# A change to a kernel

A Trainium2 kernel in raw Bass. Each change is traced through the code before it is run; then its result is given, and at the end why.

## The inputs

From the reference program:

~~~python
D_MODEL = 1024
BATCH = 1
SEQ = 512
DEPTH = 2
CTX_LEN = 256
GRID_W = 64
N_EVEN = (DEPTH + 1) // 2
N_ODD = DEPTH // 2
EPS = 1e-6
D_FOURIER = D_MODEL // 2
N_FOURIER_GROUPS = 4
FOURIER_GROUP_DIM = D_FOURIER // N_FOURIER_GROUPS
D_HYENA = D_MODEL // 2
HYENA_EMB_DIM = 33
HYENA_BANDS = (HYENA_EMB_DIM - 1) // 2
HYENA_FILTER_WIDTH = 64
HYENA_TARGET = 1e-2
HYENA_FAST_DECAY_PCT = 0.3
HYENA_SLOW_DECAY_PCT = 1.5
HYENA_MIN_DECAY = math.log(HYENA_TARGET) / HYENA_FAST_DECAY_PCT
HYENA_MAX_DECAY = math.log(HYENA_TARGET) / HYENA_SLOW_DECAY_PCT
MLA_HEADS = 16
Q_LORA_RANK = 256
KV_LORA_RANK = 128
QK_NOPE_DIM = 64
QK_ROPE_DIM = 32
V_HEAD_DIM = 64
QK_HEAD_DIM = QK_NOPE_DIM + QK_ROPE_DIM
ROPE_THETA = 10000.0
Q_BLOCK = 128
D_FF = 2816
N_MEM = 256
DA_HEADS = 4
DA_HEAD_DIM = 64
DA_V_DIM = 2 * DA_HEAD_DIM
DA_WIDTH = DA_HEADS * DA_V_DIM
HG_HEADS = 4
HG_DK = 128
HG_DV = 128
HG_WIDTH = HG_HEADS * HG_DV
HG_CHUNK = 64
HG_MIN_FORGET = 1e-20
MX_HEADS = 4
CONV_W = 3
def setup_inputs(seed=0):
    out = dict(first_inputs(seed))
    for name, value in second_inputs(seed + 1).items():
        if name != "x":
            out[name + "_2"] = value
    return out
def setup_inputs(seed=0):
    import zlib
    import numpy as np
    out = dict(_drawn_inputs(seed))
    spreads = {}
    factors = {'ctx': 3.252,
     'norm1': 7.996,
     'norm2': 33.733,
     'b_mod': 3.244,
     'ffn_conv_b': 64.0,
     'hy_conv_b': 8.0,
     'hy_filt_b1': 8.0,
     'hy_filt_b2': 8.0,
     'hy_filt_b3': 8.0,
     'hy_freq': 8.0,
     'mla_q_a_norm': 63.108,
     'mla_kv_a_norm': 64.0,
     'mla_q_norm': 58.258,
     'mla_k_norm': 64.0,
     'da_lambda_2': 3.129,
     'da_norm_g_2': 33.149,
     'hg_lb_fwd_2': 8.0,
     'hg_lb_bwd_2': 8.0,
     'hg_norm_g_2': 29.293,
     'conv_b_2': 6.651,
     'mem_2': 4.727,
     'w_mem_kv_2': 4.661}
    for name, (base, spread) in spreads.items():
        noise = np.random.default_rng([zlib.crc32(name.encode()), seed]).standard_normal(out[name].shape)
        drawn = base * np.exp(spread * noise) if base else spread * noise
        out[name] = __import__('jax').numpy.asarray(drawn.astype(out[name].dtype))
    for name, factor in factors.items():
        out[name] = (out[name] * factor).astype(out[name].dtype)
    return out
~~~

## The kernel

This version passes the check below. Parts that the changes do not touch are left out, as marked.

~~~python
import math
from contextlib import ExitStack
from functools import partial
import numpy as np
import concourse.bass as bass
from concourse import mybir
ALU = mybir.AluOpType
ACT = mybir.ActivationFunctionType
AX = mybir.AxisListType.X
F32 = mybir.dt.float32
F32R = mybir.dt.float32r
I32 = mybir.dt.int32
U8 = mybir.dt.uint8
D = 1024
S = 512
# ... lines 16 to 19 left out
LN_EPS = 1e-5
# ... lines 21 to 44 left out
    def up(self, *key):
        self.n += 1
        if key:
            assert Steps.counted or key not in self.value, key
            self.value[key] = self.n
        return self.sem, 1
    def at(self, *key):
        if not Steps.counted:
            return self.sem, self.value.get(key, 0)
        return self.sem, self.value[key]
    def now(self):
        return self.sem, self.n
# ... lines 57 to 67 left out
class Banks:
# ... lines 69 to 74 left out
    def take(self, *key):
        b = next(x for x in self.turn if x not in self.kept)
        self.turn.remove(b)
        self.turn.append(b)
        self.former[key], self.holder[b] = self.holder[b], key
        self.place[key] = b
        return b
# ... lines 82 to 89 left out
    def emptied(self, key, steps, *name):
        up = steps.up(*name)
        self.empty[key] = (steps.sem, steps.n)
        return up
    def free(self, *key):
        before = self.former[key]
        if before is None:
            return None, 0
        return self.empty[before] if Steps.counted else (None, 0)
# ... lines 99 to 106 left out
    def wait_ge(self, sem, value):
        if value > self.met.get(id(sem), 0):
            self.met[id(sem)] = value
            self.e.wait_ge(sem, value)
# ... lines 111 to 120 left out
        self.reciprocal, self.memset, self.copy_predicated = e.reciprocal, e.memset, e.copy_predicated
# ... lines 122 to 130 left out
class Ring:
# ... lines 132 to 137 left out
    def raw(self, src, n, parts=128):
# ... lines 139 to 142 left out
    def ask(self, upto):
        while self.asked < min(upto, len(self.splits)):
            src, n = self.splits[self.asked]
# ... lines 146 to 152 left out
        at = self.beside.setdefault(self.n, [])
        if name not in at:
            at.append(name)
    def ap(self, r):
        src, parts, n = self.order[r]
# ... lines 158 to 161 left out
        up = steps.up(*name)
# ... lines 163 to 169 left out
        self.last, self.kt = units[-1][0], units[-1][2]
# ... lines 171 to 175 left out
        for src, n, k0, k1 in srcs:
# ... lines 177 to 180 left out
    def rows(self, src, n0, n1, kt, per=8, k0=0, kind="n"):
# ... lines 182 to 197 left out
def program(nc, dr, out):
    ctx = ExitStack()
    with ctx:
# ... lines 201 to 204 left out
        X = sb("X", [128, 8, S])
# ... lines 206 to 213 left out
        ident = sb("ident", [128, 128])
        ones = sb("ones", [128, 128])
        masks = sb("masks", [128, 5 * 128], U8)
        T = sb("T", [128, NT, 512])
# ... lines 218 to 221 left out
        AR = nc.alloc_sbuf_tensor_at("AR", [128, ARENA], F32, offset=base)
# ... lines 223 to 225 left out
        PS = [ctx.enter_context(nc.psum_tensor(f"ps{i}", [128, 512], F32)) for i in range(8)]
        bank = Banks()
# ... lines 228 to 232 left out
        split, mod, nm, lin, filt, four = (works[x] for x in ("split", "mod", "norm", "lin", "filt", "four"))
# ... lines 234 to 238 left out
        def ps(*key):
            return PS[bank.place[key]]
        def col(name, i, parts=128):
            return pv[0:parts, PCOLS[name] + i:PCOLS[name] + i + 1]
# ... lines 243 to 304 left out
        def rest_to(pool, upto):
            while ring.rest <= min(upto, len(ring.splits) - 1):
# ... lines 307 to 311 left out
                pool.tensor_tensor(WL[:, p % SPLITS, 0:n], ring.ap(r), WH[:, p % SPLITS, 0:n],
                                   ALU.subtract).then_inc(*ring.frees(r, split.g, "low", p))
        def pair_pe(pe, L, ins, pair):
# ... lines 315 to 320 left out
            for k in range(pair[0].kt):
                c = slice(k * 128, k * 128 + 128)
                for g, streams, bs, p in opened:
# ... lines 324 to 326 left out
                    for i, (get, N, ready) in enumerate(streams):
                        o = PS[bs[i]][:, 0:N]
                        xh, xl = get(k)
                        if k == 0:
                            pe.wait_ge(*bank.free(L.name, g.key, i))
                        for done in ready(k):
                            pe.wait_ge(*done)
# ... lines 334 to 338 left out
        def unit_pe(pe, L, g, unit, streams, bs, order=None):
# ... lines 340 to 343 left out
            for k in order:
                c = slice((k - k0) * 128, (k - k0) * 128 + 128)
                high, low = WH[:, p % SPLITS, c], WL[:, p % SPLITS, c]
                first, last = k0 == 0 and k == order[0], k1 == g.kt and k == order[-1]
                for i, (get, N, ready) in enumerate(streams):
                    o = PS[bs[i]][:, 0:N]
                    xh, xl = get(k)
                    if first:
                        pe.wait_ge(*bank.free(L.name, g.key, i))
                    for done in ready(k):
                        pe.wait_ge(*done)
# ... lines 355 to 373 left out
        def token_tiles_pe(pe, L, g, ready):
            bs = [bank.take(L.name, g.key, t) for t in range(4)]
            bank.kept.update(bs)
            for p, k0, k1 in g.units:
                assert ring.next() == p
                pe.wait_ge(*split.g.at("low", p))
                for k in range(k0, k1):
                    c = slice((k - k0) * 512, (k - k0) * 512 + 512)
                    high, low = WH[:, p % SPLITS, c], WL[:, p % SPLITS, c]
                    for done in ready(k):
                        pe.wait_ge(*done)
                    xh, xl = hx(k)
                    for t in range(4):
                        tt = slice(t * 128, t * 128 + 128)
                        if k == 0:
                            pe.wait_ge(*bank.free(L.name, g.key, t))
# ... lines 390 to 402 left out
        def rows_pe(pe, c):
            b = bank.take("mod", c)
            pe.wait_ge(*bank.free("mod", c))
# ... lines 406 to 433 left out
        def adaln_pe(pe, chunks):
            def turned(c):
                b = bank.take("mod_t", c)
                pe.wait_ge(*bank.free("mod_t", c))
# ... lines 438 to 460 left out
        def some_pe(pe, c0, n):
            b = bank.take("mod_n", c0)
            pe.wait_ge(*bank.free("mod_n", c0))
# ... lines 464 to 468 left out
        def some_a(act, c0, n, waits=()):
            for done in waits:
                act.wait_ge(*done)
# ... lines 472 to 482 left out
        def first_sums_a(act, name, src, N, r):
            for k in range(8):
                if k >= 4:
                    act.wait_ge(*nm.v.at("first", name, k - 4 if k > 4 else 1))
                act.activation(T[:, 2 + k % 4 if k else r, 0:N], src(k), ACT.Square).then_inc(*nm.a.up("square", name, k))
        def first_sums_v(dve, name, N, r):
            dve.wait_ge(*nm.a.at("square", name, 0))
            for k in range(1, 8):
                dve.wait_ge(*nm.a.at("square", name, k))
                dve.wait_ge(*nm.v.now())
                dve.tensor_tensor(T[:, r, 0:N], T[:, r, 0:N], T[:, 2 + k % 4, 0:N], ALU.add).then_inc(
                    *nm.v.up("first", name, k))
        def first_sums_pe(pe, name, N, r):
            b = bank.take("sum", name)
# ... lines 497 to 510 stand in the diff
                total_pe(pe, name, 6 + s, N, T[:, 4 + (7 * len(sums) + s) % 2, 0:N], nm.a.at("square", name, 7))
        def gather_g(pool, name, k, acc, src, N, done):
            pool.wait_ge(*done)
            if k == 0:
                pool.tensor_copy(T[:, acc, 0:N], src).then_inc(*nm.g.up("add", name, k))
# ... lines 516 to 521 stand in the diff
                              ALU.add).then_inc(*bank.emptied(("sum", name), nm.v, "ms", name))
        def root_a(act, name, N, r):
            act.wait_ge(*nm.v.at("ms", name))
            act.activation(T[:, r, 0:N], T[:, r, 0:N], ACT.Sqrt).then_inc(*nm.a.up("root", name))
        def inverse_v(dve, name, N, r):
            dve.wait_ge(*nm.a.at("root", name))
            dve.reciprocal(T[:, r, 0:N], T[:, r, 0:N]).then_inc(*nm.v.up("inverse", name))
        class Stream:
            def __init__(self, name, src, N, gain, bias, parts, r=0):
                self.name, self.src, self.N, self.gain, self.bias, self.parts, self.r = name, src, N, gain, bias, parts, r
        def mod_streams(name, i, part, gains):
            res = []
            for s in range(2):
                res.append(Stream(name + "xc"[s], lambda k, s=s: xs[s][:, k, :], (S, SC)[s],
# ... lines 536 to 540 left out
        def in_pool(sts, k, s, inplace):
            return not inplace and (s == 1 if len(sts) == 2 else k % 2 == 1)
        def part_d(sts, j, k, s, inplace):
            return sts[s].src(k) if inplace else T[:, 2 + j % 4, 0:sts[s].N]
        def parts_v(dve, name, sts, inplace=False):
            items = part_items(sts)
            nst = len(sts)
            def low(j):
                k, s = items[j]
                if in_pool(sts, k, s, inplace):
                    return
                hi, lo = sts[s].parts(k)
                dve.wait_ge(*nm.a.at("high", name, j))
# ... lines 554 to 569 stand in the diff
                low(j)
        def parts_a(act, name, sts, inplace=False):
            items = part_items(sts)
            for j, (k, s) in enumerate(items):
                q, d = sts[s], part_d(sts, j, k, s, inplace)
                act.wait_ge(*nm.v.at("scaled", name, j))
                if in_pool(sts, k, s, inplace):
# ... lines 577 to 581 left out
            if inplace:
                for j, (k, s) in enumerate(items):
                    q, d = sts[s], part_d(sts, j, k, s, inplace)
                    act.wait_ge(*nm.v.at("low", name, j))
                    act.activation(d, d, ACT.Identity, bias=q.bias(k)).then_inc(*nm.a.up("kept", name, k))
        def parts_g(pool, name, sts):
            for j, (k, s) in enumerate(part_items(sts)):
                if in_pool(sts, k, s, False):
                    hi, lo = sts[s].parts(k)
                    pool.wait_ge(*nm.a.at("high", name, j))
                    pool.tensor_tensor(lo, part_d(sts, j, k, s, False), hi,
                                       ALU.subtract).then_inc(*nm.g.up("low", name, j))
        def parts_done(name, sts, s, inplace=False):
            return lambda k: [(nm.g if in_pool(sts, k, s, inplace) else nm.v).at("low", name, k * len(sts) + s)]
        def roots_v(dve, sts):
            for q in sts:
                root_v(dve, q.name, q.N, D, q.r, EPS)
            for q in sts:
                inverse_v(dve, q.name, q.N, q.r)
# ... lines 601 to 604 left out
        def norm_a(act, name, sts, c0, n):
            for q in sts:
                root_a(act, q.name, q.N, q.r)
            some_a(act, c0, n, [nm.pe.at("total", q.name) for q in sts])
            parts_a(act, name, sts)
        def ln_sums_a(act, q, n, done):
            act.wait_ge(*done)
            if n >= 2:
                act.wait_ge(*nm.g.at("add", q.name + "2", n - 2))
            act.activation(T[:, 4 + n % 2, :], X[:, n, :], ACT.Square).then_inc(*nm.a.up("square", q.name, n))
        def ln_sums_g(pool, q, n, done):
# ... lines 616 to 641 stand in the diff
            for s in range(nst):
                d = xs[s][:, n, :]
                dve.wait_ge(*split.pe.at("used", g.last))
                dve.scalar_tensor_tensor(d, ps(L.name, g.key, s)[:, 0:(S, SC)[s]],
                                         mods[layer][:, part * 8 + n, s:s + 1], d, ALU.mult, ALU.add).then_inc(
                    *bank.emptied((L.name, g.key, s), lin.v, "res", L.name, g.key, s))
        def residual_a(act, L, g, n, sums):
            for s, name in enumerate(sums):
# ... lines 650 to 653 left out
                act.activation(T[:, 4 + j % 2, 0:(S, SC)[s]], xs[s][:, n, :],
                               ACT.Square).then_inc(*nm.a.up("square", name, n))
        def residual_g(pool, n, sums):
            for s, name in enumerate(sums):
                if n == 7:
                    break
                N = (S, SC)[s]
                gather_g(pool, name, n, 6 + s, T[:, 4 + (n * len(sums) + s) % 2, 0:N], N, nm.a.at("square", name, n))
# ... lines 662 to 674 left out
        def conv_a(act, steps, name, dst, src, w1, b):
            act.activation(dst, src, ACT.Identity, scale=w1, bias=b).then_inc(*steps.up("conv", *name))
# ... lines 677 to 683 left out
        def sine_v(dve, name, dst, src, k, quarter):
            dve.wait_ge(*filt.v.now())
            dve.tensor_scalar(k, src, 1.0 / TWO_PI, 0.25 * quarter, ALU.mult, ALU.add).then_inc(*filt.v.up())
# ... lines 687 to 689 left out
            dve.tensor_scalar(k, k, MAGIC, None, ALU.subtract).then_inc(*filt.v.up())
            dve.wait_ge(*filt.v.now())
            dve.scalar_tensor_tensor(dst, k, -C1, src, ALU.mult, ALU.add).then_inc(*filt.v.up())
# ... lines 693 to 701 left out
        def filter_pe(pe):
            pe.wait_ge(*lds["z"])
            pe.wait_ge(*lds["fw"])
            for li in range(3):
                kp, before = (33, zin) if li == 0 else (64, zt)
                for h, (c0, c1) in enumerate(HALF):
# ... lines 708 to 710 left out
                    pe.wait_ge(*bank.free("filt", li, h))
# ... lines 712 to 716 left out
        def filter_v(dve):
# ... lines 718 to 732 left out
            dve.tensor_tensor(ang, sm[:, 76:80].unsqueeze(2).to_broadcast([128, 4, 8]),
                              sm[:, 68:76].unsqueeze(1).to_broadcast([128, 4, 8]), ALU.mult).then_inc(*filt.v.up())
# ... lines 735 to 800 left out
        def turn_u_pe(pe, s):
# ... lines 802 to 804 left out
            for kt in range(LT):
                b = bank.take("ut", s, kt)
                pe.wait_ge(*bank.free("ut", s, kt))
# ... lines 808 to 819 left out
        def tile_pe(pe, tb, s, kt):
            L, LT = LEN[s]
            for gp in range(2):
                b = bank.take("fa", s, kt, gp)
                pe.wait_ge(*bank.free("fa", s, kt, gp))
# ... lines 825 to 831 left out
            for d in range(2):
                b = bank.take("h", s, kt, d)
                pe.wait_ge(*bank.free("h", s, kt, d))
# ... lines 835 to 840 left out
        def tile_v(dve, s, kt):
# ... lines 842 to 866 left out
            dve.tensor_tensor(hm[s][:, kt, :], T[:, h, :], T[:, h + 1, :], ALU.subtract).then_inc(*hy.v.up("hm", s, kt))
# ... lines 868 to 888 left out
        def four_b_pe(pe, s):
# ... lines 890 to 892 left out
            for kt in range(LT):
# ... lines 894 to 899 left out
                for g in range(4):
                    pe.wait_ge(*bank.free("fb", s, g))
# ... lines 902 to 918 left out
        def four_b_v(dve, s):
            L, LT = LEN[s]
            H = L // 2
            for g in range(4):
# ... lines 923 to 926 left out
                dve.tensor_tensor(y[:, H:L], even, odd_half(s, g), ALU.subtract).then_inc(
                    *bank.emptied(("fb", s, g), four.v, "y", n))
        def sizes_pe(pe):
            b = bank.take("sizes")
            pe.wait_ge(*bank.free("sizes"))
# ... lines 932 to 940 left out
        def dft_pe(pe, i, which, r):
            s, f = ORDER[i]
            L, LT = LEN[s]
            for j in range(2):
                x = 2 * which + j
                src = ut[s] if which else (hp, hm)[j][s]
# ... lines 947 to 1053 left out
        def idft_a(act, s):
            L = LEN[s][0]
            act.wait_ge(*hy.v.at("rn"))
            for c in range(4):
                act.wait_ge(*hy.pe.at("idft", s, c))
                act.wait_ge(*hy.pe.at("dft", 1 + s, 3, 0))
                act.activation(last_tile(s, c).rearrange("p (t e) -> p e t", e=2),
                               ps("idft", s, c)[:, 0:L].rearrange("p (e t) -> p e t", e=2), ACT.Identity,
                               scale=rn[:, s, c:c + 1]).then_inc(*bank.emptied(("idft", s, c), hy.a, "last", s, c))
# ... lines 1063 to 1363 left out
        def low_rank_a(act):
            for g in L_a.groups:
                cast_to(act, g.last + 2)
                act.wait_ge(*split.pe.at("used", g.last))
                gain = col("mla_q_a_norm", g.key) if g.key < 2 else col("mla_kv_a_norm", 0)
# ... lines 1369 to 1496 left out
        def heads_a(act, n):
# ... lines 1498 to 1509 left out
            for t in range(6):
                act.wait_ge(*mla.pe.at("kv", n, t))
                kv = ps("kv", n, t)[:, :].rearrange("p (h c) -> p h c", h=4)
                act.activation(ktok[:, t, :].rearrange("p (h c) -> p h c", h=4)[:, :, 0:64], kv[:, :, 0:64], ACT.Identity,
                               scale=rkv[:, t:t + 1]).then_inc(*mla.a.up())
                act.activation(VT[n % 2][:, t, :].rearrange("p (h c) -> p h c", h=4), kv[:, :, 64:128], ACT.Identity,
                               scale=rkv[:, t:t + 1]).then_inc(*bank.emptied(("kv", n, t), mla.a, "kv", n, t))
# ... lines 1517 to 1528 left out
            pool.tensor_tensor(squares_of(x), batch(x), batch(x), ALU.mult).then_inc(*mla.g.up("square", n, x))
# ... lines 1530 to 1606 left out
        def lat_scores_pe(pe, i):
# ... lines 1608 to 1610 left out
            for j, (c0, c1) in enumerate(CUTS):
                b = bank.take("ls", i, j)
                pe.wait_ge(*bank.free("ls", i, j))
                pe.matmul(PS[b][:, 0:c1 - c0], QT[n % 2][0:96, h, t * 128:t * 128 + 128], KT[n % 2][0:96, h, c0:c1], True,
                          True).then_inc(*att.pe.up("scores", i, j))
        def lat_max_v(dve, i):
            s8 = sums(i)
            if i >= 4:
                dve.wait_ge(*att.g.at("scaled", i - 4))
# ... lines 1620 to 1626 left out
        def lat_exp_a(act, i):
# ... lines 1628 to 1631 left out
            for j, (c0, c1) in enumerate(CUTS):
                act.activation(Pb[i % 3][:, c0:c1], ps("ls", i, j)[:, 0:c1 - c0], ACT.Exp, bias=s8[:, 2:3],
                               scale=factor(rq, i), accum_out=s8[:, 3 + j:4 + j]).then_inc(
                    *bank.emptied(("ls", i, j), att.a, "exp", i, j))
        def lat_sum_v(dve, i):
# ... lines 1637 to 1640 left out
            dve.reciprocal(s8[:, 5:6], s8[:, 5:6]).then_inc(*att.v.up("sum", i))
        def lat_scale_g(pool, i):
            pool.wait_ge(*att.v.at("sum", i))
            pool.wait_ge(*att.a.at("exp", i, 1))
            pool.tensor_tensor(Pb[i % 3], Pb[i % 3], sums(i)[:, 5:6].to_broadcast([128, 768]), ALU.mult).then_inc(
                *att.g.up("scaled", i))
        def lat_turn_pe(pe, i):
            for x in range(2):
                b = bank.take("lt", i, x)
                pe.wait_ge(*bank.free("lt", i, x))
                pe.wait_ge(*att.g.at("scaled", i))
# ... lines 1652 to 1664 left out
        def lat_values_pe(pe, v, part):
            n, q = v // 4, v // 2
            c0 = v % 2 * 256
            if part == 0 and v % 2 == 0:
                bank.hold("lv", q)
                pe.wait_ge(*bank.free("lv", q))
# ... lines 1671 to 1694 left out
        def lat_low_v(dve, k):
            dve.wait_ge(*trn.a.at("o", k))
            if k < 6:
                dve.tensor_tensor(mixed(k)[1], OT[:, k, :], mixed(k)[0], ALU.subtract).then_inc(*trn.v.up("o", k))
            else:
                dve.tensor_tensor(mixed(k)[1], ps("lv", k)[:, :], mixed(k)[0], ALU.subtract).then_inc(
# ... lines 1701 to 1782 left out
        def scores_pe(pe, A, i):
            for j, kap in enumerate(A.keys(i)):
                b = bank.take("s", A.name, i, j)
                pe.wait_ge(*bank.free("s", A.name, i, j))
                for done in A.ready:
                    pe.wait_ge(*done)
                pe.matmul(PS[b][:, 0:kap.shape[1]], A.q(i), kap, True, True).then_inc(*att.pe.up("scores", A.name, i, j))
        def exp_v(dve, A, i):
# ... lines 1791 to 1796 left out
            if n == 2:
                dve.tensor_scalar(s8[:, 2:3], s8[:, 0:1], s8[:, 1:2], -A.scale, ALU.max, ALU.mult).then_inc(
                    *att.v.up("max", A.name, i))
            else:
                dve.tensor_scalar(s8[:, 2:3], s8[:, 0:1], -A.scale, None, ALU.mult).then_inc(
                    *att.v.up("max", A.name, i))
        def exp_a(act, A, i):
# ... lines 1804 to 1807 left out
            for j, kap in enumerate(A.keys(i)):
                n = kap.shape[1]
                act.activation(A.P[:, i % 2, o:o + n], ps("s", A.name, i, j)[:, 0:n], ACT.Exp, bias=s8[:, 2:3],
                               scale=A.scale, accum_out=s8[:, 3 + j:4 + j]).then_inc(
                    *bank.emptied(("s", A.name, i, j), att.a, "exp", A.name, i, j))
                o += n
        def turn_pe(pe, A, i):
            for x in range(0, A.nk, 4):
                b = bank.take("t", A.name, i, x // 4)
                pe.wait_ge(*bank.free("t", A.name, i, x // 4))
# ... lines 1818 to 1836 left out
        def values_pe(pe, A, i):
            b = bank.take("v", A.name, i)
            pe.wait_ge(*bank.free("v", A.name, i))
# ... lines 1840 to 1846 left out
        def values_v(dve, A, i):
# ... lines 1848 to 1852 left out
            dve.reciprocal(s8[:, 5:6], s8[:, 3:4]).then_inc(*att.v.up())
# ... lines 1854 to 1857 left out
        def plus_v(dve, L, g, n, first, kept):
# ... lines 1859 to 1861 left out
            if first:
                dve.wait_ge(*nm.a.at("kept", kept, n))
                dve.scalar_tensor_tensor(X[:, n, :], X[:, n, :], ALPHA, o, ALU.mult, ALU.add).then_inc(*up)
            else:
                dve.tensor_tensor(X[:, n, :], X[:, n, :], o, ALU.add).then_inc(*up)
        def ln_stream(name, gname, bname, at):
            return Stream(name, lambda k: X[:, k, :], S, lambda k: col(gname, at + k), lambda k: col(bname, at + k), hx)
        def ln_v(dve, q):
# ... lines 1870 to 1876 stand in the diff
        MIX = (MIXD, MIXX, MIXH)
        qt, kt_, vt = buf(0, 4, 512), buf(2048, 4, 512), buf(4096, 4, 512)
        qT2, kT2 = buf(6144, 4, 512), buf(8192, 4, 512)
        scr2 = buf(10240, 512)
# ... lines 1881 to 1886 left out
        def tok_pe(pe, l, ready):
            for g in L_tok[l].groups:
                token_pe(pe, L_tok[l], g, ready)
            for h in range(4):
                for x, (src, dst) in enumerate(((qt, qT2), (kt_, kT2))):
                    b = bank.take("qk", l, h, x)
                    pe.wait_ge(*bank.free("qk", l, h, x))
                    pe.wait_ge(*da.v.at("rotated", l))
                    for t in range(4):
                        m = pe.transpose(PS[b][:, t * 128:t * 128 + 128], src[:, t, h * 128:h * 128 + 128], ident[:, :])
# ... lines 1897 to 1911 left out
        def tok_v(dve, l):
# ... lines 1913 to 1934 left out
            dve.tensor_tensor(sm[:, 78:79], sm[:, 77:78], sm[:, 76:77], ALU.subtract).then_inc(*da.v.up())
# ... lines 1936 to 1941 left out
        def da_pe(pe, l, stage, i):
            h, c = i // 4, (i % 4) * 128
            if stage == 0:
                for d in range(2):
                    b = bank.take("ds", l, i, d)
                    pe.wait_ge(*bank.free("ds", l, i, d))
# ... lines 1948 to 1951 left out
            elif stage == 3:
                b = bank.take("dt", l, i)
                pe.wait_ge(*bank.free("dt", l, i))
# ... lines 1955 to 1958 left out
            elif stage == 4:
                b = bank.take("dv", l, i)
                pe.wait_ge(*bank.free("dv", l, i))
# ... lines 1962 to 1966 left out
        def da_v(dve, l, stage, i):
# ... lines 1968 to 1974 left out
            elif stage == 2:
                dve.wait_ge(*da.a.at("exp", l, i, 1))
                dve.reciprocal(s8[:, 6:8], s8[:, 4:6]).then_inc(*da.v.up())
# ... lines 1978 to 1984 left out
        def da_a(act, l, stage, i):
            s8 = st[:, (i % 4) * 8:(i % 4) * 8 + 8]
            if stage == 1:
# ... lines 1988 to 1992 left out
                for d, Pc in ((0, P0), (1, P1)):
                    act.activation(Pc[:, i % 3, :], ps("ds", l, i, d)[:, :], ACT.Exp, bias=s8[:, 2 + d:3 + d], scale=0.125,
# ... lines 1995 to 2000 left out
                act.copy(PT2[:, i % 2, :], ps("dt", l, i)[:, :]).then_inc(
                    *bank.emptied(("dt", l, i), da.a, "flip", l, i))
            elif stage == 4:
                h = i // 4
# ... lines 2005 to 2012 stand in the diff
                r = ring.raw(dr["w_mk"][l][n], 1024)
                pe.wait_ge(*ring.landed(r))
# ... lines 2015 to 2023 stand in the diff
                    k = 2 * q + j
                    for t in range(2):
                        pe.wait_ge(*bank.free("mv", l, t))
                        m = pe.matmul(PS[bs[t]][:, :], CX[:, k, t * 128:t * 128 + 128],
                                      ring.ap(r)[:, j * 512:j * 512 + 512], k == 0, k == 7)
                m.then_inc(*ring.frees(r, mem.pe, "mv", l, q))
# ... lines 2030 to 2037 left out
        def mem_pe(pe, l, ready):
            if l == 0:
                mem_values_pe(pe, l)
                yield
            for g in L_mq[l].groups:
                linear_pe(pe, L_mq[l], lambda g: [(hx, S, ready)], groups=[g])
# ... lines 2044 to 2110 left out
        def totals(half, slot, h, odd):
            step = 2048 // half
            at = TOTS[half] + slot * step + h * (512 // half) + odd
            first = AR[:, at:at + 1]
            return first, step
        def other_halves(half, h, query):
            first, step = totals(half, 1 if query else 0, h, 1)
            return bass.AP(tensor=first.tensor, offset=first.offset,
                           ap=[first.ap[0], [2, 256 // half], [step - 1, 2], [0, half]])
        def bounds_v(dve, l):
            for d, name in enumerate(("hg_lb_fwd_2", "hg_lb_bwd_2")):
# ... lines 2122 to 2126 left out
                dve.tensor_tensor(e0, a[0], m, ALU.subtract).then_inc(*hg.v.up())
                dve.tensor_tensor(e1, a[1], m, ALU.subtract).then_inc(*hg.v.up("lb", l, d))
# ... lines 2129 to 2131 left out
                dve.reciprocal(m, m).then_inc(*hg.v.up())
# ... lines 2133 to 2142 left out
                dve.tensor_tensor(lb, lb, e0, ALU.subtract).then_inc(*hg.v.up())
# ... lines 2144 to 2165 left out
        def totals_v(dve, l, first, last):
            for n in range(first, last):
# ... lines 2168 to 2174 left out
                else:
                    src = AR[:, former:former + 2 * w].rearrange("p (x s) -> p x s", s=2)
                    dve.wait_ge(*hg.v.now())
                    dve.tensor_tensor(AR[:, at:at + w], src[:, :, 0], src[:, :, 1], ALU.mult).then_inc(*hg.v.up())
# ... lines 2179 to 2200 left out
        HV_TILES = (2, 2, 2, 2, 2, 2, 2, 1, 1)
        def units_at(l, at):
            first, last = sum(HV_TILES[:at]), sum(HV_TILES[:at + 1])
# ... lines 2204 to 2237 left out
        def equal_pe(pe, l, h):
            b = bank.take("eq", l, h)
            pe.wait_ge(*bank.free("eq", l, h))
# ... lines 2241 to 2249 left out
        def level_pe(pe, l, lev, h):
            half = 1 << lev
            b = bank.take("lev", l, lev, h)
            pe.wait_ge(*bank.free("lev", l, lev, h))
# ... lines 2254 to 2343 left out
        def far_pe(pe, l, h):
            for side in range(2):
                b = bank.take("far", l, h, side)
                pe.wait_ge(*bank.free("far", l, h, side))
# ... lines 2348 to 2365 left out
        def recur_out_pe(pe, l, h):
            b = bank.take("ho", l, h)
            pe.wait_ge(*bank.free("ho", l, h))
# ... lines 2369 to 2376 left out
        def recur_out_a(act, l, h):
            act.wait_ge(*hg.pe.at("out", l, h))
            act.activation(T[:, h, :], ps("ho", l, h)[:, :], ACT.Square).then_inc(*hg.a.up("squared", l, h))
# ... lines 2380 to 2399 left out
        def gain_v(dve, l, h):
# ... lines 2401 to 2403 left out
            dve.tensor_tensor(x3, x3, rows[:, g0:g0 + 128].unsqueeze(1).to_broadcast([128, 4, 128]), ALU.mult).then_inc(
# ... lines 2405 to 2407 left out
        def finish_v(dve, l, h):
# ... lines 2409 to 2413 left out
            dve.tensor_scalar(s, s, 1.0 / 128, EPS, ALU.mult, ALU.add).then_inc(*hg.v.up("ms", l, h))
            yield
            dve.wait_ge(*hg.a.at("root", l, h))
            dve.reciprocal(s, s).then_inc(*hg.v.up())
# ... lines 2418 to 2425 left out
        def finish_a(act, l, h):
            yield
            s = sizes_of(h)
            act.wait_ge(*hg.v.at("ms", l, h))
            act.activation(s, s, ACT.Sqrt).then_inc(*hg.a.up("root", l, h))
        def mixed(k):
            return FR[:, k, 0, :], FR[:, k, 1, :]
        def mix_turn_pe(pe, l, k):
            b = bank.take("mix", l, k)
            pe.wait_ge(*bank.free("mix", l, k))
# ... lines 2436 to 2450 left out
        def mix_low_v(dve, l, k):
            dve.wait_ge(*trn.a.at("mix", l, k))
            dve.tensor_tensor(mixed(k)[1], ps("mix", l, k)[:, :], mixed(k)[0],
                              ALU.subtract).then_inc(*bank.emptied(("mix", l, k), trn.v, "mix", l, k))
# ... lines 2455 to 2491 left out
        def ffb_a(act, l):
            last_ffn_a(act, L_ffb[l], ln_2[l], lambda j, n: col("conv_w_2", 132 * l + 44 * j + n),
                       lambda n: col("conv_b_2", 44 * l + n), True)
        ln_in = ln_stream("ln_in", "ln_in_g_2", "ln_in_b_2", 0)
        ln_1 = [ln_stream(f"ln1_{l}", "ln1_g_2", "ln1_b_2", 8 * l) for l in range(2)]
        ln_2 = [ln_stream(f"ln2_{l}", "ln2_g_2", "ln2_b_2", 8 * l) for l in range(2)]
        ins_of = [ln_in, ln_2[0]]
        def tensor(pe):
            pe.wait_ge(*lds["ident"])
            pe.wait_ge(*st0.g.at("ones"))
# ... lines 2502 to 2504 left out
            for s, name in enumerate(("n0x", "n0c")):
                first_sums_pe(pe, name, (S, SC)[s], s)
# ... lines 2507 to 2519 left out
            low_rank_pe(pe)
            latent_pe(pe)
            mla_out_pe(pe)
            ring.here("mem0")
# ... lines 2524 to 2530 stand in the diff
                diff(lambda stage, i: da_pe(pe, l, stage, i), mem_pe(pe, l, ready))
                A = mem_attention(l)
                memory(lambda stage, i: (scores_pe, Nothing(), turn_pe, values_pe)[stage](pe, A, i), iter(()))
                recur_in_pe(pe, l, ready)
                hv = hv_pe(pe, l, ready)
                recurrence(lambda at: [next(hv) for _ in range(HV_TILES[at])], lambda h: equal_pe(pe, l, h), lambda lev, h: level_pe(pe, l, lev, h),
                           lambda h: far_pe(pe, l, h), lambda h: recur_out_pe(pe, l, h), lambda h: iter(()),
                           lambda k: mix_turn_pe(pe, l, k))
# ... lines 2539 to 2550 stand in the diff
            dve.tensor_reduce(pick[:, :], ident[:, :].rearrange("p (g s) -> p s g", g=4), AX,
                              ALU.add).then_inc(*mod.v.up("pick"))
            dve.wait_ge(*lds["masks"])
# ... lines 2554 to 2578 left out
            ln_v(dve, ln_in)
            for l in range(2):
# ... lines 2581 to 2588 left out
                           lambda h: finish_v(dve, l, h), lambda k: mix_low_v(dve, l, k))
                mix_v(dve, l, ins_of[l].name)
                ln_v(dve, ln_1[l])
                ffb_v(dve, l, ln_1[l].name)
# ... lines 2593 to 2603 stand in the diff
            act.activation(cs[:, :, 0], pv[:, PCOLS["c"]:PCOLS["c"] + 8], ACT.Silu).then_inc(*mod.a.up())
            act.activation(cs[:, :, 1], pv[:, PCOLS["c_ctx"]:PCOLS["c_ctx"] + 8], ACT.Silu).then_inc(*mod.a.up("cond"))
            act.wait_ge(*lds["x"])
            first_sums_a(act, "n0x", lambda k: X[:, k, :], S, 0)
            act.wait_ge(*lds["cx"])
            act.wait_ge(*nm.v.at("first", "n0x", 7))
# ... lines 2610 to 2614 left out
            for q in sts:
                root_a(act, q.name, q.N, q.r)
# ... lines 2617 to 2633 left out
            last_ffn_a(act, L_ffn1, ln_in, lambda j, n: col("ffn_conv_w", 66 + 22 * j + n),
                       lambda n: col("ffn_conv_b", 22 + n), False)
            ln_a(act, ln_in)
            mem_keys_a(act, 0)
            for l in range(2):
# ... lines 2639 to 2647 left out
                mix_a(act, l, ln_1[l])
                ln_a(act, ln_1[l])
                if l == 0:
                    mem_keys_a(act, 1)
                ffb_a(act, l)
# ... lines 2653 to 2659 stand in the diff
                    *nm.a.up("last", k))
        def gpsimd(pool):
            pool.memset(cs[:, :, :], 0.0).then_inc(*st0.g.up("zero"))
            pool.memset(ones[:, :], 1.0).then_inc(*st0.g.up("ones"))
# ... lines 2664 to 2676 left out
            last_ffn_g(pool, L_ffn1, ln_in)
            for l in range(2):
# ... lines 2679 to 2685 left out
                mix_g(pool, l, ln_1[l])
                last_ffn_g(pool, L_ffb[l], ln_2[l])
        def sync(sp):
            sp.dma_start(pv[:, :], dr["pv"]).then_inc(*lds["pv"])
            sp.dma_start(ident[:, :], dr["ident"]).then_inc(*lds["ident"])
            sp.dma_start(X[:, :, :], dr["xT"]).then_inc(*lds["x"])
            sp.dma_start(CX[:, :, :], dr["ctxT"]).then_inc(*lds["cx"])
            sp.dma_start(buf(20480, 640).bitcast(I32), dr["masks"]).then_inc(*lds["masks"])
            for r in range(len(ring.order) + 1):
# ... lines 2695 to 2708 left out
                if r < len(ring.order):
                    src, parts, n = ring.order[r]
                    if r >= SLOTS:
                        sp.wait_ge(*ring.freed[r - SLOTS])
                    sp.dma_start(ring.ap(r), src).then_inc(ring.landed(r)[0], 16)
            for k in range(0, 8, 2):
                sp.wait_ge(*nm.a.at("last", k + 1))
                sp.dma_start(out[:, k:k + 2, :], X[:, k:k + 2, :]).then_inc(s_out, 16)
# ... lines 2717 to 2804 left out
        K, N = w.shape[-2:]
# ... lines 2806 to 2809 left out
        K, N = w.shape[-2:]
# ... lines 2811 to 2866 left out
~~~

## The check

Each version is built for the chip and then run in the instruction-level simulator with its race detector on. The run must end, and the outputs must be finite and agree with the reference within bounds. A version can fail by a data race, a semaphore race, a deadlock, NaN or inf, wrong values, a read of memory that it has not written, or a refusal by the build. The simulator fills memory that was never written with NaN and refuses most reads of bytes that still belong to an earlier tile.

## Change 1, to the kernel above

~~~diff
--- before.py
+++ after.py
@@ -497,14 +497,13 @@
             pe.wait_ge(*bank.free("sum", name))
             pe.wait_ge(*nm.v.at("first", name, 7))
             pe.matmul(PS[b][:, 0:N], ones[:, :], T[:, r, 0:N], True, True).then_inc(*nm.pe.up("total", name))
-        def total_pe(pe, name, acc, N, last, done, bname="sum"):
-            b = bank.take(bname, name)
-            pe.wait_ge(*bank.free(bname, name))
+        def total_pe(pe, name, acc, N, last, done):
+            b = bank.take("sum", name)
+            pe.wait_ge(*bank.free("sum", name))
             pe.wait_ge(*nm.g.at("add", name, 6))
             pe.matmul(PS[b][:, 0:N], ones[:, :], T[:, acc, 0:N], True, False)
             pe.wait_ge(*done)
-            pe.matmul(PS[b][:, 0:N], ones[:, :], last, False, True).then_inc(
-                *nm.pe.up("total" if bname == "sum" else "mean", name))
+            pe.matmul(PS[b][:, 0:N], ones[:, :], last, False, True).then_inc(*nm.pe.up("total", name))
         def totals_pe(pe, sums):
             for s, name in enumerate(sums):
                 N = (S, SC)[s]
@@ -516,6 +515,20 @@
             else:
                 pool.wait_ge(*nm.g.at("add", name, k - 1))
                 pool.tensor_tensor(T[:, acc, 0:N], T[:, acc, 0:N], src, ALU.add).then_inc(*nm.g.up("add", name, k))
+        def quarters_pe(pe, b, at, src, N, first, last):
+            w = N // 4
+            for g in range(4):
+                m = pe.matmul(PS[b][32 * g:32 * g + 32, at:at + w], ones[:, 0:32], src[:, g * w:g * w + w], first, last)
+            return m
+        def whole_pe(pe, name, N, at):
+            w = N // 4
+            b = bank.take("whole", name)
+            pe.wait_ge(*bank.free("whole", name))
+            pe.wait_ge(*nm.v.at("inverse", name))
+            for g in range(4):
+                m = pe.matmul(PS[b][:, g * w:g * w + w], ones[32 * g:32 * g + 1, :], T[32 * g:32 * g + 1, 0, at:at + w],
+                              True, True)
+            m.then_inc(*nm.pe.up("whole", name))
         def root_v(dve, name, N, DD, r, eps):
             dve.wait_ge(*nm.pe.at("total", name))
             dve.tensor_scalar(T[:, r, 0:N], ps("sum", name)[:, 0:N], 1.0 / DD, eps, ALU.mult,
@@ -554,16 +567,19 @@
                 dve.scalar_tensor_tensor(lo, part_d(sts, j, k, s, inplace), sts[s].bias(k), hi, ALU.add,
                                          ALU.subtract).then_inc(*nm.v.up("low", name, j))
             for q in sts:
-                dve.wait_ge(*nm.v.at("inverse", q.name))
+                dve.wait_ge(*(nm.pe.at("whole", q.name) if inplace else nm.v.at("inverse", q.name)))
             dve.wait_ge(*nm.v.now())
             for j, (k, s) in enumerate(items):
                 if inplace:
-                    dve.wait_ge(*nm.g.at("off", sts[0].name, k))
+                    dve.wait_ge(*(nm.v if k < OFF else nm.g).at("off", sts[0].name, k))
                 if j >= 4 and not inplace:
                     dve.wait_ge(*(nm.g if in_pool(sts, *items[j - 4], inplace) else nm.v).at("low", name, j - 4))
                 q = sts[s]
-                dve.scalar_tensor_tensor(part_d(sts, j, k, s, inplace), q.src(k), q.gain(k), T[:, q.r, 0:q.N], ALU.mult,
-                                         ALU.mult).then_inc(*nm.v.up("scaled", name, j))
+                root = ps("whole", q.name)[:, :] if inplace else T[:, q.r, 0:q.N]
+                up = nm.v.up("scaled", name, j) if k < 7 or not inplace else bank.emptied(("whole", q.name), nm.v, "scaled",
+                                                                                          name, j)
+                dve.scalar_tensor_tensor(part_d(sts, j, k, s, inplace), q.src(k), q.gain(k), root, ALU.mult,
+                                         ALU.mult).then_inc(*up)
                 if j >= nst:
                     low(j - nst)
             for j in range(len(items) - nst, len(items)):
@@ -616,26 +632,51 @@
             if n < 7:
                 gather_g(pool, q.name, n, 6, X[:, n, :], S, done)
                 gather_g(pool, q.name + "2", n, 7, T[:, 4 + n % 2, :], S, nm.a.at("square", q.name, n))
+        OFF = 2
         def ln_pe(pe, q, done):
-            total_pe(pe, q.name, 6, S, X[:, 7, :], done, "mean")
-            total_pe(pe, q.name + "2", 7, S, T[:, 5, :], nm.a.at("square", q.name, 7))
+            name = q.name
+            mean, first, second = (bank.take(x, name) for x in ("mean", "first", "sum"))
+            for x in ("mean", "first", "sum"):
+                pe.wait_ge(*bank.free(x, name))
+            pe.wait_ge(*nm.g.at("add", name, 6))
+            pe.matmul(PS[mean][:, :], ones[:, :], T[:, 6, :], True, False)
+            quarters_pe(pe, first, 0, T[:, 6, :], S, True, False)
+            pe.wait_ge(*nm.g.at("add", name + "2", 6))
+            quarters_pe(pe, second, 0, T[:, 7, :], S, True, False)
+            pe.wait_ge(*done)
+            quarters_pe(pe, first, 0, X[:, 7, :], S, False, True).then_inc(*nm.pe.up("first total", name))
+            pe.matmul(PS[mean][:, :], ones[:, :], X[:, 7, :], False, True).then_inc(*nm.pe.up("mean", name))
+            pe.wait_ge(*nm.a.at("square", name, 7))
+            quarters_pe(pe, second, 0, T[:, 5, :], S, False, True).then_inc(*nm.pe.up("total", name))
+        def off_v(dve, q, k):
+            dve.wait_ge(*nm.pe.at("mean", q.name))
+            if k == OFF - 1:
+                dve.wait_ge(*nm.a.at("mean", q.name))
+                up = bank.emptied(("mean", q.name), nm.v, "off", q.name, k)
+            else:
+                up = nm.v.up("off", q.name, k)
+            dve.scalar_tensor_tensor(X[:, k, :], ps("mean", q.name)[:, :], -1.0 / D, X[:, k, :], ALU.mult,
+                                     ALU.add).then_inc(*up)
         def spread_v(dve, q):
-            mean = ps("mean", q.name)[:, :]
-            dve.wait_ge(*nm.a.at("mean", q.name))
-            dve.scalar_tensor_tensor(T[:, 2, :], mean, 1.0 / D, T[:, 1, :], ALU.mult, ALU.mult).then_inc(
-                *bank.emptied(("mean", q.name), nm.v))
+            t = T[:, 0, 0:128]
+            dve.wait_ge(*nm.a.at("square of mean", q.name))
+            dve.wait_ge(*nm.pe.at("total", q.name))
+            dve.scalar_tensor_tensor(t, ps("sum", q.name)[:, 0:128], 1.0 / D, T[:, 2, 0:128], ALU.mult,
+                                     ALU.subtract).then_inc(*bank.emptied(("sum", q.name), nm.v))
             dve.wait_ge(*nm.v.now())
-            dve.wait_ge(*nm.pe.at("total", q.name + "2"))
-            dve.scalar_tensor_tensor(T[:, 0, :], ps("sum", q.name + "2")[:, :], 1.0 / D, T[:, 2, :], ALU.mult,
-                                     ALU.subtract).then_inc(*bank.emptied(("sum", q.name + "2"), nm.v))
-            dve.wait_ge(*nm.v.now())
-            dve.tensor_scalar(T[:, 0, :], T[:, 0, :], 0.0, LN_EPS, ALU.max, ALU.add).then_inc(*nm.v.up("ms", q.name))
-            inverse_v(dve, q.name, S, 0)
+            dve.tensor_scalar(t, t, 0.0, LN_EPS, ALU.max, ALU.add).then_inc(*nm.v.up("ms", q.name))
+            off_v(dve, q, 0)
+            dve.wait_ge(*nm.a.at("root", q.name))
+            dve.reciprocal(t, t).then_inc(*nm.v.up("inverse", q.name))
+            off_v(dve, q, 1)
         def mean_a(act, q):
+            act.wait_ge(*nm.pe.at("first total", q.name))
+            act.activation(T[:, 2, 0:128], ps("first", q.name)[:, 0:128], ACT.Square, scale=1.0 / D).then_inc(
+                *bank.emptied(("first", q.name), nm.a, "square of mean", q.name))
             act.wait_ge(*nm.pe.at("mean", q.name))
             act.mul(T[:, 1, :], ps("mean", q.name)[:, :], 1.0 / D).then_inc(*nm.a.up("mean", q.name))
         def ln_g(pool, q):
-            for k in range(8):
+            for k in range(OFF, 8):
                 pool.wait_ge(*nm.a.at("mean", q.name))
                 pool.tensor_tensor(X[:, k, :], X[:, k, :], T[:, 1, :], ALU.subtract).then_inc(*nm.g.up("off", q.name, k))
         def residual_v(dve, L, g, n, part, layer, nst):
@@ -1870,7 +1911,7 @@
             spread_v(dve, q)
             parts_v(dve, q.name, [q], True)
         def ln_a(act, q):
-            root_a(act, q.name, S, 0)
+            root_a(act, q.name, 128, 0)
             parts_a(act, q.name, [q], True)
         flat = CX[:, :, :].rearrange("p a b -> p (a b)").rearrange("p (a b) -> p a b", a=4)
         MIXD, MIXX, MIXH = buf(20480, 4, 512), buf(22528, 4, 512), flat
@@ -2005,8 +2046,10 @@
                 act.wait_ge(*da.pe.at("values", l, i))
                 act.copy(MIXD[:, i % 4, h * 128:h * 128 + 128], ps("dv", l, i)[:, 0:128]).then_inc(
                     *bank.emptied(("dv", l, i), da.a, "out", l, i))
-        def mem_keys_pe(pe, l):
+        def mem_keys_pe(pe, l, between):
             for n in range(4):
+                if n == 1:
+                    between()
                 b = bank.take("mk", l, n)
                 pe.wait_ge(*bank.free("mk", l, n))
                 pe.wait_ge(*lds[f"mem{l}"])
@@ -2015,9 +2058,11 @@
                 for k in range(8):
                     m = pe.matmul(PS[b][:, 0:SC], ring.ap(r)[:, k * 128:k * 128 + 128], CX[:, k, :], k == 0, k == 7)
                 m.then_inc(*ring.frees(r, mem.pe, "mk", l, n))
-        def mem_values_pe(pe, l):
+        def mem_values_pe(pe, l, between=lambda: None):
             bs = [bank.take("mv", l, t) for t in range(2)]
             for q in range(4):
+                if q == 1:
+                    between()
                 r = ring.raw(dr["w_mv"][l][0][q], 1024)
                 pe.wait_ge(*ring.landed(r))
                 for j in range(2):
@@ -2524,7 +2569,7 @@
             sts = mod_streams("n3", 1, 3, "norm2")[0:1]
             ffn_pe(pe, L_ffn1, lambda s: parts_done("n3", sts, s))
             ln_pe(pe, ln_in, lin.v.at("res", L_ffn1.name, L_ffn1.groups[-1].key, 0))
-            mem_keys_pe(pe, 0)
+            mem_keys_pe(pe, 0, lambda: whole_pe(pe, ln_in.name, S, 0))
             for l in range(2):
                 ready = parts_done(ins_of[l].name, [ins_of[l]], 0, True)
                 tok_pe(pe, l, ready)
@@ -2539,12 +2584,15 @@
                 mix_pe(pe, l)
                 ln_pe(pe, ln_1[l], lin.v.at("res", L_mix[l].name, 7, 0))
                 if l == 0:
-                    mem_keys_pe(pe, 1)
+                    mem_keys_pe(pe, 1, lambda: whole_pe(pe, ln_1[0].name, S, 0))
+                else:
+                    whole_pe(pe, ln_1[1].name, S, 0)
                 ready1 = parts_done(ln_1[l].name, [ln_1[l]], 0, True)
                 ffn_pe(pe, L_ffb[l], lambda s: ready1)
                 ln_pe(pe, ln_2[l], lin.v.at("res", L_ffb[l].name, L_ffb[l].groups[-1].key, 0))
                 if l == 0:
-                    mem_values_pe(pe, 1)
+                    mem_values_pe(pe, 1, lambda: whole_pe(pe, ln_2[0].name, S, 0))
+            whole_pe(pe, ln_2[1].name, S, 0)
         def vector(dve):
             dve.wait_ge(*lds["pv"])
             dve.wait_ge(*lds["ident"])
@@ -2593,11 +2641,12 @@
                 if l == 0:
                     ln_v(dve, ln_2[l])
             spread_v(dve, ln_2[1])
-            dve.wait_ge(*nm.v.now())
+            dve.wait_ge(*nm.pe.at("whole", ln_2[1].name))
             for k in range(8):
-                dve.wait_ge(*nm.g.at("off", ln_2[1].name, k))
-                dve.scalar_tensor_tensor(X[:, k, :], X[:, k, :], col("ln2_g_2", 8 + k), T[:, 0, :], ALU.mult,
-                                         ALU.mult).then_inc(*nm.v.up("last", k))
+                dve.wait_ge(*(nm.v if k < OFF else nm.g).at("off", ln_2[1].name, k))
+                up = nm.v.up("last", k) if k < 7 else bank.emptied(("whole", ln_2[1].name), nm.v, "last", k)
+                dve.scalar_tensor_tensor(X[:, k, :], X[:, k, :], col("ln2_g_2", 8 + k), ps("whole", ln_2[1].name)[:, :],
+                                         ALU.mult, ALU.mult).then_inc(*up)
         def scalar(act):
             act.wait_ge(*lds["pv"])
             act.wait_ge(*st0.g.at("zero"))
@@ -2653,7 +2702,7 @@
                 if l == 0:
                     ln_a(act, ln_2[l])
                     mem_values_a(act, 1)
-            root_a(act, ln_2[1].name, S, 0)
+            root_a(act, ln_2[1].name, 128, 0)
             for k in range(8):
                 act.wait_ge(*nm.v.at("last", k))
                 act.activation(X[:, k, :], X[:, k, :], ACT.Identity, bias=col("ln2_b_2", 8 + k)).then_inc(
~~~

### Trace

1. The hunks, in order.
 - `total_pe` loses `bname`; bank key "sum" only.
 - New `quarters_pe` (four matmuls into partition quarters of one bank) and `whole_pe` (bank "whole", four one-row matmuls from `T[32g,0,:]`).
 - `parts_v`: in place, the root is read from PSUM "whole"; offs for k<2 are awaited on `nm.v`; k=7 empties the bank.
 - `ln_pe`: banks "mean", "first", "sum". `off_v` subtracts the mean from X0 and X1 on the Vector engine. `spread_v` works on `T[:,0,0:128]`. `mean_a` adds a Square into `T[:,2,0:128]`. `ln_g` runs k=2..7.
 - `ln_a` and the last `root_a`: width 128.
 - `mem_keys_pe`, `mem_values_pe`: a `between` call placing `whole_pe`; two direct calls for `ln_1[1]` and `ln_2[1]`.
 - Final scaling reads "whole" and empties it.

2. `total_pe`. The remaining printed caller is `totals_pe`, which passes name, `6 + s`, N, last and done, and no bname. The signature fits. The old "mean" step is now raised in `ln_pe`, and "total" under `name` instead of `name + "2"`; `spread_v` waits for the new name. Consistent.

3. `quarters_pe` with N=512: w=128, and for g=0..3 the output is `PS[b][32g:32g+32, 0:128]`, stationary `ones[:,0:32]` with K=128, moving `src[:,128g:128g+128]`. Output starts are 0, 32, 64, 96, which are column tile positions. Is one quarter's start flag harmful to another's open sum? The Trainium skill's PSUM page says a first matmul clears bits over the bank only on the 32-partition quadrants it writes. Quarter 3's start leaves quarters 0 to 2 alone, and the second trip has `first=False` and adds. All 128 partitions of columns 0:128 are written, so both later reads of `[:, 0:128]` see written bytes.

4. The arithmetic. "first" holds sum(x), "sum" holds sum(x²), both with token 128g+c at partitions 32g..32g+31, column c. ACT forms (sum/1024)² by `scale=1.0 / D`; DVE forms sum/1024 minus that, clamps at 0, adds LN_EPS; ACT takes the root, DVE the reciprocal. `whole_pe` multiplies a row of ones at partition 32g by the row `T[32g, 0, 0:128]` into columns 128g..128g+127 on all partitions. Token order is restored. The product with one has a single term.

5. Is `whole_pe` legal? Both operands start at the same partition, 0/32/64/96, with K=1, M=128, N=128; the output lies in one bank. Each of the four starts clears only bits, and nothing accumulates afterwards, so data of earlier quarters stay. These four lie in different row tiles of one bank, however, and they follow one another without a wait. The PSUM page warns that writes from different row tiles into one bank can collide on silicon. The accesses are on one engine's queue and their columns are disjoint, so no byte is disputed. Whether the checker models this collision is not shown; it stays a risk.

6. `ln_pe` ordering. PE waits add(name,6), starts "mean" and "first", waits add(name+"2",6), starts "second", waits `done`, finishes "first", "mean", waits square 7, finishes "sum". ACT issues square 7 in `ln_sums_a`; its printed waits are residual and pool add 5, neither dependent on this PE tail. `mean_a` waits first total, then mean, both before the square-7 wait. No cycle.

7. `off_v`. For k=0 X0 is rewritten after the PE's "mean". Prior readers: ACT's square 0 and Pool's gather 0. The gather chains wait on their predecessors, and PE has waited for both add 6 values before raising "mean", so both readers are ordered. X1 likewise. X2..X7 remain Pool's, and X7, read by PE in "mean" and "first", is rewritten only after ACT's "mean", which follows PE's.

8. The bank "mean" is now read by ACT (`act.mul`) and by DVE (`off_v`). For k=1, `dve.wait_ge(*nm.a.at("mean", q.name))` precedes the emptying, so a later PE writer is ordered after both. For k=0 DVE waits for PE "mean" and, earlier, on ACT only for "square of mean", which precedes `act.mul`. The two reads are therefore unordered. Two reads cannot make a data race on bytes, yet the PSUM page says that ACT and DVE reads of one bank and quadrant at once also collide. In likely timing, DVE's k=0 read comes after "total", four more matmuls past "mean", and two DVE instructions; ACT's copy starts straight after "mean". Overlap is possible but not certain; a detector that counts reads against reads would report it.

9. `spread_v` on one engine: stt, `nm.v.now()` wait, tensor_scalar ("ms"), off 0, wait for ACT root, reciprocal ("inverse"), off 1. The root waits "ms", so the reciprocal reads ACT's value. `T[:,2,0:128]` was written by ACT and "square of mean" is waited. The ACT write of T2 follows "first total", which follows the last residual; earlier T2 uses in the left-out feed-forward lines cannot be checked.

10. `parts_v`, in place. j=0: waits "whole", off 0 on `nm.v`; j=1 off 1 on `nm.v`; j=2..7 on `nm.g`, names raised by `range(OFF, 8)`. Operands: X in SBUF, `ps("whole")` in PSUM, one PSUM tensor input, legal. At k=7 the step "scaled" is raised through `emptied`, with the same key (name, j=7), so ACT's wait finds it. The DVE reads 0..6 precede in its queue.

11. Deadlock through `between`. PE runs mk 0, then `whole_pe` waits "inverse". DVE's inverse needs ACT's root. ACT runs `ln_a` before `mem_keys_a`, so the root is not behind mk work. mk 1 to 3 need no emptied mk 0: mean, first, sum, mk0, whole, mk1..3 make 8 banks of a rotating 8. For `mem_values_pe`, mv0 and mv1 are taken first, then "whole": six banks. Each former holder belongs to earlier work, barring banks kept in left-out lines. For `ln_1[1]` and `ln_2[1]` PE waits directly. No loop appears.

12. Reuse of T0. PE reads rows of T0 in `whole_pe`; DVE's work after off 1 waits "whole" first, and ACT's next waits "scaled", so overwriters come after. In the final loop DVE waits "whole", offs on the right semaphore, and empties at k=7; ACT still waits "last" k. Closed.

13. Weighing. Names, widths, written bytes, bank emptying and engine order agree. The riskiest new access is DVE's off 0 read of "mean" beside ACT's copy; both only read, and the bank's reuse is closed by the wait at `k == OFF - 1`. Second is the row-tile sequence in `whole_pe`, on one queue with disjoint columns. A bank-conflict report would be the first failure if either is counted. The forecast is a pass, with that reservation.

Verdict before the run: it passes the check (chance of passing: 66 in 100).

### Result

The version failed with a data race.

~~~text
PsumBankConflict: PSUM bank conflict (core 0): DVE READ(ps5) and the earlier Activation READ(ps5) both use PSUM bank 5, partitions 0-31, and nothing orders them: the earlier instruction is Activation instruction #1043 and engine DVE is only synchronized with Activation instructions through #1042.
Prior Instruction I-24952 : ACT Activation wait:S[norm_matmuls]>=9 out=[dt.float32@T_set+512:[[4096, 128], [1, 512]]] in=[dt.float32@ps5_set:[[512, 128], [1, 512]], 0, 0.0009765625, 0] func=ActivationFunctionType.Identity  update:S[norm_scalar]++1
Current Instruction I-20427 : DVE TensorScalarPtr out=[dt.float32@X_set:[[4096, 128], [1, 512]]] in=[dt.float32@ps5_set:[[512, 128], [1, 512]], -0.0009765625, dt.float32@X_set:[[4096, 128], [1, 512]]] op0=AluOpType.mult reverse0=False op1=AluOpType.add reverse1=False apply_transpose=False is_tensor_scalar_addr=False is_scalar_tensor_tensor=True is_tensor_tensor_scan=False negate_second_output=False  update:S[norm_vector]++1
~~~

## Trying a fix

Step 8 found this fault: the message's DVE read of ps5 is `off_v`'s `k == 0` instruction, and Activation #1043 is `act.mul` in `mean_a`. DVE knows ACT only through #1042, so every `off_v` must wait for ACT's "mean".

~~~diff
--- before.py
+++ after.py
@@ -651,6 +651,6 @@
         def off_v(dve, q, k):
             dve.wait_ge(*nm.pe.at("mean", q.name))
+            dve.wait_ge(*nm.a.at("mean", q.name))
             if k == OFF - 1:
-                dve.wait_ge(*nm.a.at("mean", q.name))
                 up = bank.emptied(("mean", q.name), nm.v, "off", q.name, k)
             else:
~~~

Both Vector reads of "mean" now follow ACT's copy, in every norm that calls `spread_v`. No cycle appears: `act.mul` waits only for the PE's "mean", and the root that needs "ms" comes later on ACT. What remains is a fault that the stop hid: ACT's write of `T[:, 2, 0:128]` in later norms, against users in left-out lines, or the row tiles of `whole_pe`. A pass is likely. Chance of passing: 80 in 100.

The patched version failed with a data race.

~~~text
PsumBankConflict: PSUM bank conflict (core 0): PE WRITE(ps2) and the earlier PE WRITE(ps2) both use PSUM bank 2, partitions 0-31, and nothing orders them: the earlier instruction is PE instruction #7701 and engine PE is only synchronized with PE instructions through #7692. PSUM collision: two Tensor Engine matmuls from different row tiles (stationary operands at SBUF partitions 0 and 32, tiling mode 32x128) write the same PSUM bank quadrant (partitions 0-127 and 0-127) without ordering. The PE array runs different row tiles of one tiling mode concurrently; on trn2 this is NRT error 1004 (PSUM_COLLISION) at 4 or more fp32 columns per matmul and silently wrong sums at 1-2 columns. Order the two with a semaphore wait, or put them on different banks. (neuron-cc's scheduler fences such pairs, in a pass concourse does not run; Tile serializes the accesses to each PSUM bank.)
[cut]
~~~

### A second try, on top of the first

The first fault is gone: the run got past `off_v` to one that it hid, the row-tile risk of step 5. The message is cut, but names two unordered PE writes to ps2 from stationary operands at SBUF partitions 0 and 32. In `whole_pe`, added by the change, `ones[32 * g:32 * g + 1, :]` gives each of four matmuls its own row tile, and all write `PS[b]` on partitions 0-127. The earlier write is #7701; PE knows itself only through #7692, and the eight matmuls of `mem_keys_pe` for n = 0 would account for the gap. Queue order and disjoint columns do not help. Each of the first three matmuls has to raise a step that PE awaits before the next. Four banks would also do, but enlarge the rotation. `quarters_pe` differs by column tile and quadrant, so it needs nothing.

~~~diff
--- before.py
+++ after.py
@@ -527,4 +527,7 @@
             pe.wait_ge(*nm.v.at("inverse", name))
             for g in range(4):
+                if g > 0:
+                    m.then_inc(*nm.pe.up())
+                    pe.wait_ge(*nm.pe.now())
                 m = pe.matmul(PS[b][:, g * w:g * w + w], ones[32 * g:32 * g + 1, :], T[32 * g:32 * g + 1, 0, at:at + w],
                               True, True)
~~~

Every row tile now starts after the completion of the one before, so no pair of the four is unordered. Each wait is for an increment already issued on PE, so it cannot deadlock; three unnamed steps per call shift later counts, which `up` and `at` carry along. The fourth still raises "whole". What remains is a third hidden fault, such as ACT's write of T2 against left-out users in later norms. A pass is likely. Chance of passing: 80 in 100.

The patched version passed the check.

The pass confirms both orders together; the last hunk was not tested without the first, and the patched version was not run on a chip. The patch cures both faults and gives up only overlap: ACT's copy with off 0, and the four row tiles with one another. The first try's order of `act.mul` ahead of the root on ACT rests on the call of `mean_a`, which stands in left-out lines; the run that ended bears it out. No other printed place needs mending.

## Why change 1 failed

The Trainium skill's PSUM page counts a ScalarE read against a VectorE read of one bank and quadrant. Before the change, `spread_v` took ACT's "mean" before its own read. On a chip an overlap raises `PSUM_COLLISION` and mostly returns wrong data. The same page bars unordered writes from different row tiles to one bank and quadrant; the earlier `total_pe` used all 128 rows.

The trace in hindsight. Step 8 reached the exact pair and wrote "The two reads are therefore unordered", and it cited the collision rule. It then let "Overlap is possible but not certain" decide, and step 13 closed it with "both only read". The check asks for an order and not for a likely overlap. Step 13's "engine order agree" was false for this pair, and step 8 had already shown it.

Step 5 named the second fault and the rule for it, but let "one engine's queue" and disjoint columns soften it to a risk. The second run shows that the simulator does count that collision, and the first fault had only stopped the run before it. Both reservations of step 13 therefore should have been a verdict of failure.

Step 11 found no deadlock, with a reservation about kept banks. The patched version takes the same banks in the same order and its run ended, so that finding holds.

To carry over. When a change gives an engine a read of a PSUM bank and quadrant that another engine also reads, check that a wait orders the first of the new reads, not only the one that empties the bank; unordered reads count as a conflict. Check likewise that matmuls from different row tiles of one tiling mode into one bank and quadrant are ordered by a wait or an explicit drain, because queue order is not enough.
